# A change to a kernel

A Trainium2 kernel in raw Bass. Each change is traced through the code before it is run; then its result is given, and at the end why.

## The inputs

From the reference program:

~~~python
D_MODEL = 1024
BATCH = 1
SEQ = 512
DEPTH = 1
MIX_WIDTH = D_MODEL
SSM_WIDTH = MIX_WIDTH // 2
ATTN_WIDTH = MIX_WIDTH - SSM_WIDTH
SSM_GROUP = 16
SSM_GROUPS = SSM_WIDTH // SSM_GROUP
SSM_STATE = 64
HEAD_DIM = 64
N_HEADS = ATTN_WIDTH // HEAD_DIM
IDX_HEADS = 8
IDX_DIM = 64
TOPK_MAX = 256
QBLOCK = 32
NUM_BUCKETS = 32
MAX_DISTANCE = 128
EPS = 1e-6
DT_MIN = 1e-3
DT_MAX = 1e-1
SPLITS = (SSM_WIDTH, SSM_WIDTH, ATTN_WIDTH, ATTN_WIDTH, ATTN_WIDTH, ATTN_WIDTH,
          IDX_HEADS * IDX_DIM, IDX_DIM, IDX_HEADS)
IN_WIDTH = 2 * SSM_WIDTH + 4 * ATTN_WIDTH + IDX_HEADS * IDX_DIM + IDX_DIM + IDX_HEADS
RET_HEADS = 4
RET_DK = 128
RET_DV = 256
RET_CHUNK = 128
GLA_HEADS = 4
GLA_DK = 128
GLA_DV = 256
GLA_RANK = 16
GLA_TAU = 16.0
GLA_LOG_GATE_MIN = -1.0
GLA_CHUNK = 64
SWA_Q_HEADS = 16
SWA_KV_HEADS = 4
SWA_HEAD_DIM = 64
SWA_WINDOW = 128
N_BRANCH = 3
BRANCH_WIDTH = RET_HEADS * RET_DV
D_FF = -(-8 * D_MODEL // (3 * 256)) * 256
NORM_EPS = 1e-6
GN_EPS = 1e-5
def setup_inputs(seed=0):
    out = dict(first_inputs(seed))
    for name, value in second_inputs(seed + 1).items():
        if name != "x":
            out[name + "_2"] = value
    return out
def setup_inputs(seed=0):
    import zlib
    import numpy as np
    out = dict(_drawn_inputs(seed))
    spreads = {}
    factors = {'rel_bias': 2.826,
     'norm_g': 4.743,
     'b_ada': 7.967,
     'q_gain': 8.0,
     'k_gain': 8.0,
     'a_re': 64.0,
     'a_im': 64.0,
     'log_dt': 64.0,
     'b_re': 64.0,
     'b_im': 64.0,
     'c_re': 64.0,
     'c_im': 64.0,
     'b_glu': 64.0,
     'ret_norm_b_2': 18.232,
     'attn_sinks_2': 51.139,
     'norm_mix_post_2': 4.848,
     'ret_norm_w_2': 7.289,
     'gla_w_alpha2_2': 3.169,
     'gla_b_alpha_2': 8.0,
     'gla_norm_w_2': 6.835,
     'norm_ffn_pre_2': 3.573,
     'norm_ffn_post_2': 4.953}
    for name, (base, spread) in spreads.items():
        noise = np.random.default_rng([zlib.crc32(name.encode()), seed]).standard_normal(out[name].shape)
        drawn = base * np.exp(spread * noise) if base else spread * noise
        out[name] = __import__('jax').numpy.asarray(drawn.astype(out[name].dtype))
    for name, factor in factors.items():
        out[name] = (out[name] * factor).astype(out[name].dtype)
    return out
~~~

## The kernel

This version passes the check below. Parts that the changes do not touch are left out, as marked.

~~~python
from contextlib import ExitStack
import numpy as np
import concourse.bass as bass
from concourse import mybir
P = 128
SEQ = 512
D = 1024
KT = D // P
TT = SEQ // P
WC = 256
EPS_RMS = 1e-6
EPS_GN = 1e-5
# ... lines 13 to 16 left out
HEADS = 8
# ... lines 18 to 21 left out
D_FF = 2816
FT = D_FF // P
# ... lines 24 to 30 left out
VEC = {}
# ... lines 32 to 36 left out
def _cols(name, c0, n, kt=KT, row0=0):
# ... lines 38 to 86 left out
ACT_TILES = [("norm0", 8), ("z", 4), ("y", 8), ("norm1", 8), ("y2", 16),
             ("y0", 8), ("y1", 8), ("merged", 8), ("norm2", 8), ("f", FT)]
# ... lines 89 to 103 left out
def plan():
    groups, tiles = {}, []
    g = s = raw = 0
    for name, ts in STAGES:
        groups[name] = []
        if name in RAW_STAGES:
            for t in ts:
                tiles.append(("raw", raw, t))
                groups[name].append((len(tiles) - 1, raw))
                raw += 1
            continue
        per = TILES_PER_GROUP.get(name, 1)
        for i in range(0, len(ts), per):
            groups[name].append(Group(g, [t[2] for t in ts[i:i + per]], s))
            for t in ts[i:i + per]:
                tiles.append(("split", s, t))
                s += 1
            g += 1
    return groups, tiles
def hybrid_blocks(nc, wstream, xT, vecs, consts, head_rows, onehot, rel_bias, ssm_vec, ssm_b, ssm_c, d_skip,
# ... lines 124 to 126 left out
    G, STREAM = plan()
    SPLIT_TILES = sum(kind == "split" for kind, _, _ in STREAM)
    SPLIT_AT = [i for i, (kind, _, _) in enumerate(STREAM) if kind == "split"]
# ... lines 130 to 134 left out
    with ctx:
# ... lines 136 to 145 left out
        def sem(name):
            return ctx.enter_context(nc.semaphore(name))
# ... lines 148 to 156 left out
        ones = sb("ones", [P, P])
# ... lines 158 to 168 left out
        tval = sb("tval", [P, 2, SEQ])
        sqb = sb("sqb", [P, 2, SEQ])
        sgb = sb("sgb", [P, 2, SEQ])
# ... lines 172 to 179 left out
        (h_hi, h_lo, win_re, win_im, bb_re, bb_im, b_re, b_im, c_re, c_im, sv, pw_re, pw_im, tmp, btab, mrow, grow, silu_g, silu_w,
         down, xr, xa, xb, ga_, gb_, bias, merged,
# ... lines 182 to 184 left out
         gq, gk, gv, kdT, ebl, ga, al2, rst, la, lb, eb, kd, am, st, mo, w_wide, g_hi, g_lo) = placed(
            (H0, "h_hi", [P, KT, SEQ], f32r), (H0 + 16 * K, "h_lo", [P, KT, SEQ], f32r),
            (F0 + 16 * K, "win_re", [P, PAIRS, P], f32), (F0 + 24 * K, "win_im", [P, PAIRS, P], f32),
            *[(F0 + 82 * K + i * K, n, [P, PAIRS, GCH], f32)
              for i, n in enumerate(("bb_re", "bb_im", "b_re", "b_im", "c_re", "c_im"))],
# ... lines 190 to 195 left out
            (H0, "down", [P, KT, SEQ], f32),
            (X0, "xr", [P, KT, SEQ], f32),
            *[(X0 + 4 * K * i, n, [P, PAIRS, CHUNKS], f32) for i, n in enumerate(("xa", "xb", "ga_", "gb_"))],
# ... lines 199 to 201 left out
            (F0, "f_hi", [P, FT, SEQ], f32r), (F0 + 44 * K, "f_lo", [P, FT, SEQ], f32r),
# ... lines 203 to 223 left out
            *[(F0 + (64 + 2 * i) * K, n, [GCH if n in ("ga", "al2") else P, SEQ], f32)
              for i, n in enumerate(("ga", "al2", "rst", "la", "lb", "eb", "kd"))],
# ... lines 226 to 228 left out
        flat = tval[:, :, :].rearrange("p a n -> p (a n)")
        oh, rb, dsk = flat[0:32, 0:BIAS_LEN], flat[0:32, 640:640 + HEADS], small[0:GCH, 32:32 + GROUPS]
        bank = [ctx.enter_context(nc.psum_tensor(f"bank{i}", [P, SEQ], f32)) for i in range(8)]
# ... lines 232 to 240 left out
        sq_ready, sq_used, presum_ready = sem("sq_ready"), sem("sq_used"), sem("presum_ready")
        root_ready, rstd_ready = sem("root_ready"), sem("rstd_ready")
        dve_step, act_step, pool_step = sem("dve_step"), sem("act_step"), sem("pool_step")
        in_small, in_cst, in_ssm, in_b, in_c = (sem("in_small"), sem("in_cst"), sem("in_ssm"), sem("in_b"), sem("in_c"))
        in_x, consts_set, norm_spread = [sem(f"in_x{i}") for i in range(4)], sem("consts_set"), sem("norm_spread")
# ... lines 246 to 261 left out
        rel_psum, relu_ready, rel_used = sem("rel_psum"), sem("relu_ready"), sem("rel_used")
        lg_psum, lg_ready, p_exp, p_norm = sem("lg_psum"), sem("lg_ready"), sem("p_exp"), sem("p_norm")
        lg_read, pt_psum, pt_ready, pv_psum, pv_read = sem("lg_read"), sem("pt_psum"), sem("pt_ready"), sem("pv_psum"), sem("pv_read")
        gain_high, gain_low = sem("gain_high"), sem("gain_low")
        x_reload, x1_done, x1_stored, x1_back = sem("x_reload"), sem("x1_done"), sem("x1_stored"), sem("x1_back")
        sc_psum, a_ready, o_psum, o_copied = sem("sc_psum"), sem("a_ready"), sem("o_psum"), sem("o_copied")
        gate_ready = sem("gate_ready")
        on_ready, dec_loaded = sem("on_ready"), sem("dec_loaded")
        hst_ready, hroot_ready, ot_ready, ot_psum = sem("hst_ready"), sem("hroot_ready"), sem("ot_ready"), sem("ot_psum")
        gz_psum, gz_ready, gsp_ready, gb_ready, gexp_ready = sem("gz_psum"), sem("gz_ready"), sem("gsp_ready"), sem("gb_ready"), sem("gexp_ready")
# ... lines 272 to 279 stand in the diff
        PRESUM = ("norm0", "norm1", "post1", "norm2", "post2")
        SQ0, ROOT = {}, {}
        for i, name in enumerate(STATS):
            SQ0[name] = sum(sizes[n] for n in STATS[:i])
            ROOT[name] = i
        def v(name, m):
            a, _ = VEC[name]
            return vec[:, a + m:a + m + 1]
        def done(name, i, b=2):
            return 2 * G[name][i].g + b
# ... lines 290 to 299 left out
        HALF = SEQ // 2
        def hi_of(s):
            return w_wide[:, :, :] if s in WIDE else w_hi[:, s % 2]
        def end_bank(t, half):
            return bank_of(2 * G["ffn_down"][3].g + 2 * t + half)
# ... lines 305 to 307 left out
        def end_cols(t):
            return slice(t * HALF, t * HALF + HALF)
# ... lines 310 to 331 left out
        def stat_bank(name):
            return bank[4 if name == "norm2" else STAT_BANK.get(name[:3], 4)]
# ... lines 334 to 339 left out
        by_token = sqb[:, :, :].rearrange("p a (t c) -> p (a t) c", c=256)
# ... lines 341 to 350 left out
        def prob(i, qt):
            return (sgb, sqb)[i // 2 % 2][:, i % 2, 0:P * (qt + 1)]
        SIG, n_sig = {}, 0
        for name, n in (("glu", 4), ("merge2", 8), ("ret_g", 8), ("merge0", 8), ("gla_g", 8),
                        ("merge1", 8), ("ffn_up", FT)):
# ... lines 356 to 368 left out
        def _(sp):
# ... lines 370 to 372 left out
            for i in range(4):
                sp.dma_start(xr[:, 2 * i:2 * i + 2, :], xT[:, 2 * i:2 * i + 2, :]).then_inc(in_x[i], 16)
            sp.dma_start(cst[:, :], consts).then_inc(in_cst, 16)
            for i, (kind, n, (_, _, kt, _)) in enumerate(STREAM):
# ... lines 377 to 382 left out
                if kind == "split" and n == G["out1"][1].s:
                    sp.wait_ge(lg_ready, 32)
                    sp.dma_start(xr[:, :, :], xT).then_inc(x_reload, 16)
# ... lines 386 to 391 left out
                if i == 8:
# ... lines 393 to 395 left out
                    continue
                sp.dma_start(w_raw[:, i % RAW_SLOTS, 0:kt, :],
                             wstream[i][:, 0:kt * WC].rearrange("p (t c) -> p t c", c=WC)
                             ).then_inc(raw_loaded[i % RAW_SLOTS], 16)
            sp.wait_ge(x1_stored, 16)
            for t in range(2):
                for m in range(KT):
                    sp.wait_ge(out_ready, KT * t + m + 1)
                    sp.dma_start(outT[:, m, end_cols(t)], down[:, m, end_cols(t)]).then_inc(out_stored, 16)
            sp.wait_ge(out_stored, 16 * 2 * KT)
        @block.gpsimd
        def _(pool):
            pool.memset(silu_w[:, :, :], 0.0).then_inc(silu_zero, 1)
            pool.memset(ones[:, :], 1.0).then_inc(consts_set, 1)
# ... lines 410 to 428 left out
            pool.dma_start(sgb[0:HEADS, 0, :], head_rows).then_inc(heads_loaded, 16)
# ... lines 430 to 444 left out
            pool.dma_start(x1_dram, xr[:, :, :].rearrange("p t n -> p (t n)")).then_inc(x1_stored, 16)
# ... lines 446 to 450 left out
            pool.dma_start(xr[:, :, :].rearrange("p t n -> p (t n)"), x1_dram).then_inc(x1_back, 16)
            pool.wait_ge(x1_back, 16)
        @block.tensor
        def _(pe):
            def mm(out, lhsT, rhs, start, stop):
                return pe.matmul(out, lhsT, rhs, start=start, stop=stop)
            def gemm_half(gr, half, kind, hi, lo, k0=0, permuted=False, need=None, count=1, counts=None,
                          ready=act_low, fill=None, quarters=None):
                kt, s = gr.kts[0], gr.s
# ... lines 460 to 465 left out
                if kind == "fm":
                    c = slice(half * P, half * P + P)
                    out = bank[bk][:, :]
                    for k in range(kt):
# ... lines 470 to 557 left out
            def stats_of(name, lhsT, m0, m1):
                n, s0, r = sizes[name], SQ0[name], ROOT[name]
                if r and m0 == 0:
                    pe.wait_ge(root_ready, r)
                for m in range(m0, m1):
                    pe.wait_ge(sq_ready, s0 + m + 1)
                    mm(stat_bank(name)[:, :], lhsT, sqb[:, (s0 + m) % 2, :], m == 0, m == n - 1)\
                        .then_inc(sq_used, 1)
# ... lines 566 to 573 left out
            def last_stats(name):
                for m in (6, 7):
                    pe.wait_ge(sq_ready, SQ0[name] + m + 1)
                    if name == "post1":
# ... lines 578 to 580 left out
                        ins.then_inc(sq_used, 1)
                        continue
                    mm(stat_bank(name)[:, :], ones[:, :], sqb[:, m % 2, :], False, m == 7).then_inc(sq_used, 1)
# ... lines 584 to 593 left out
            for i in range(8):
                ada_groups("ada_shift_scale", i, silu_w, bank[4 + i // 2][:, i % 2 * WC:i % 2 * WC + WC])
                if i == 2:
# ... lines 597 to 600 left out
                    ins.then_inc(norm_spread, 1)
# ... lines 602 to 605 left out
                if i == 0:
# ... lines 607 to 609 left out
                    ins.then_inc(sq_used, 1)
# ... lines 611 to 648 left out
            def query_stats(c):
                s0 = SQ0["q"]
                if c == 0:
                    pe.wait_ge(mod_ready, 4)
                pe.wait_ge(sq_ready, s0 + c + 1)
# ... lines 654 to 656 left out
                ins.then_inc(sq_used, 1)
            def key_stats(c):
                s0 = SQ0["k"]
                pe.wait_ge(sq_ready, s0 + c + 1)
# ... lines 661 to 663 left out
                ins.then_inc(sq_used, 1)
# ... lines 665 to 823 left out
            def swa_logits(n):
# ... lines 825 to 829 left out
                for i in range(2):
                    for r in range(2):
                        rows = slice(64 * r, 64 * r + 64)
# ... lines 833 to 915 left out
            for w, gr in enumerate(G["ret_g"]):
# ... lines 917 to 931 left out
            for h, gr in enumerate(G["gla_v"]):
# ... lines 933 to 941 left out
            def chunk_states(h, n0, n1):
                for n in range(n0, n1):
                    pr = slice((n % 2) * 64, (n % 2) * 64 + 64)
# ... lines 945 to 953 left out
            for h in range(4):
# ... lines 955 to 965 left out
                for e in range(2):
# ... lines 967 to 969 left out
                    for n in range(max(4 * e, 1), 4 * e + 4):
                        rows = slice(n % 2 * 64, n % 2 * 64 + 64)
# ... lines 972 to 985 left out
            for i, gr in enumerate(G["merge1"]):
# ... lines 987 to 990 left out
            for w, gr in enumerate(G["out2"]):
# ... lines 992 to 996 left out
            mm(stat_bank("post1")[:, :], ones[:, :], rstd[:, :], True, True).then_inc(norm_spread, 1)
# ... lines 998 to 1004 left out
            for k in range(KT):
                pe.wait_ge(act_low, AT["norm2"] + k + 1)
                for gr, half, wh, wl in wide:
                    out, c = bank[pbanks(gr)[half]][:, :], slice(half * P, half * P + P)
                    mm(out, wh[:, k, c], h_hi[:, k, :], k == 0, False)
                    mm(out, wh[:, k, c], h_lo[:, k, :], False, False)
                    ins = mm(out, wl[:, k, c], h_hi[:, k, :], False, k == KT - 1)
                    if k == KT - 1:
                        ins.then_inc(group_done, 1)
            gemm_half(G["ffn_up"][1], 1, "fm", h_hi, h_lo)
            pe.wait_ge(presum_ready, PRESUM.index("norm2") + 1)
            mm(stat_bank("norm2")[:, :], ones[:, :], rstd[:, :], True, True).then_inc(sq_used, 1)
            for gr in G["ffn_up"][2:]:
# ... lines 1018 to 1037 stand in the diff
            gr = G["ffn_down"][3]
            for t in range(2):
                for half in range(2):
                    pe.wait_ge(bank_free[end_bank(t, half)], end_uses(t, half))
                for j, kt in enumerate(gr.kts):
                    wh, wl = hi_of(gr.s + j), w_low_of(gr.s + j)
                    pe.wait_ge(w_low, gr.s + j + 1)
                    for half in range(2):
                        c = slice(half * P, half * P + P)
                        out = bank[end_bank(t, half)][:, 0:HALF]
                        for k in range(kt):
                            a = KT * j + k
                            pe.wait_ge(act_low, AT["f"] + a + 1)
                            mm(out, wh[:, k, c], f_hi[:, a, end_cols(t)], a == 0, False)
                            mm(out, wh[:, k, c], f_lo[:, a, end_cols(t)], False, False)
# ... lines 1053 to 1061 stand in the diff
            steps = 0
            def settle(ins):
                nonlocal steps
                steps += 1
                ins.then_inc(act_step, 1)
                act.wait_ge(act_step, steps)
            def split_high(s):
                if s >= SPLIT_TILES:
                    return
                i = SPLIT_AT[s]
                kt = STREAM[i][2][2]
# ... lines 1073 to 1078 left out
                act.copy(hi_of(s)[:, 0:kt, :], w_raw[:, i % RAW_SLOTS, 0:kt, :]).then_inc(w_high, 1)
# ... lines 1080 to 1082 left out
            def high(a, dst, src=None):
                act.wait_ge(act_val, a + 1)
                act.copy(dst, tval[:, a % 2, :] if src is None else src).then_inc(act_high, 1)
            def square(name, m, src):
                i = SQ0[name] + m
                if i >= 2:
                    act.wait_ge(sq_used, i - 1)
                act.activation(sqb[:, i % 2, :], src, ACT.Square).then_inc(sq_ready, 1)
            def root_of(name, n, e=0):
                act.wait_ge(sq_used, SQ0[name] + sizes[name])
                if ROOT[name]:
                    act.wait_ge(rstd_ready, ROOT[name])
                act.activation(root[:, :], stat_bank(name)[:, :], ACT.Sqrt, bias=eps[:, e:e + 1],
                               scale=1.0 / n).then_inc(root_ready, 1)
# ... lines 1097 to 1109 left out
            settle(act.activation(btab[:, 0:320], bank[4][0:HEADS, 0:320], ACT.Copy, scale=-1.0))
            act.activation(btab[:, 320:640], bank[5][0:HEADS, 0:320], ACT.Copy, scale=-1.0).then_inc(bias_copied, 1)
            act.wait_ge(consts_set, 3)
            def input_high(m0, m1):
                for m in range(m0, m1):
                    act.wait_ge(act_val, AT["norm0"] + m + 1)
                    act.activation(h_hi[:, m, :], tval[:, m % 2, :], ACT.Identity,
# ... lines 1117 to 1120 left out
            for m in range(KT):
                act.wait_ge(in_x[m // 2], 16)
                square("norm0", m, xr[:, m, :])
            sqrt_table()
            act.wait_ge(sq_used, SQ0["norm0"] + KT)
            act.activation(nroot, bank[3][:, 0:TT], ACT.Sqrt, bias=eps[:, 0:1], scale=1.0 / D).then_inc(root_ready, 1)
            settle(act.activation(warm[:, :], eps[:, 0:1], ACT.Sin))
            modulation_row(0)
            def half_turn(x, turn):
                settle(act.activation(x, turn, ACT.Sin, scale=-0.5 * TURN))
            def sine(x):
                act.activation(x, x, ACT.Sin, scale=-TURN)
            def cosine(x):
                settle(act.activation(x, x, ACT.Square, scale=2.0 ** 0.5))
                return act.activation(x, x, ACT.Identity, scale=-1.0, bias=ones[:, 0:1])
# ... lines 1136 to 1146 left out
            def evacuate(gr, half, dst, scale=1.0):
                bk = pbanks(gr)[half]
                act.wait_ge(group_done, 2 * gr.g + half + 1)
                act.activation(dst, bank[bk][:, :], ACT.Copy, scale=scale).then_inc(bank_free[bk], 1)
# ... lines 1151 to 1161 left out
            act.activation(sqb[64:64 + HEADS, 0, :], bank[bk[0]][64:64 + HEADS, :], ACT.Copy,
                           scale=float(HEADS) ** -0.5).then_inc(wi_row, 1)
# ... lines 1164 to 1167 left out
            for w, gr in enumerate(G["q_idx"]):
# ... lines 1169 to 1172 left out
            for w, gr in enumerate(G["ssm_u"]):
# ... lines 1174 to 1192 left out
            def relus(i0, i1):
                for i in range(i0, i1):
# ... lines 1195 to 1198 left out
                    act.activation(sgb[:, i % 2, 0:P * (qt + 1)], bank[REL_BANKS[i % 4]][:, 0:P * (qt + 1)],
                                   ACT.Relu).then_inc(relu_ready, 1)
            def head_chunk(name, m, dst):
# ... lines 1202 to 1206 left out
                act.wait_ge(sq_ready, SQ0[name] + m + 1)
# ... lines 1208 to 1215 left out
            act.activation(toep[:, :, :], ones[:, 0:1, None].to_broadcast([P, GROUPS, P]), ACT.Copy, scale=0.0)\
               .then_inc(toep_zero, 1)
            act.wait_ge(sq_used, SQ0["q"] + 4)
            act.wait_ge(rstd_ready, ROOT["q"])
            act.activation(stat[:, 4, :], bank[4][:, 0:32], ACT.Sqrt, bias=eps[:, 0:1],
                           scale=1.0 / 64).then_inc(root_ready, 1)
# ... lines 1222 to 1224 left out
            for half in range(2):
                for i, (dst, bk) in enumerate(((ga_, 4 + half), (gb_, 6 + half))):
# ... lines 1227 to 1241 left out
            act.wait_ge(sq_used, SQ0["k"] + 4)
            act.wait_ge(rstd_ready, ROOT["k"])
            act.activation(stat[:, 0, :], bank[3][:, 0:32], ACT.Sqrt, bias=eps[:, 0:1],
                           scale=1.0 / 64).then_inc(root_ready, 1)
            for w, gr in enumerate(G["v"]):
                if w == 0:
# ... lines 1248 to 1251 left out
                    continue
# ... lines 1253 to 1331 left out
            def attn_high(qt):
                a = y_attn(qt)
                act.wait_ge(act_val, a + 1)
                act.copy(y_hi[:, 4:8, qt * P:qt * P + P],
                         tval[:, a % 2, :].rearrange("p (c q) -> p c q", q=P)).then_inc(act_high, 1)
# ... lines 1337 to 1388 left out
            def gate(gr, half, func, at, m):
# ... lines 1390 to 1392 left out
                act.activation(sgb[:, m % 2, :], bank[bk][:, :], func).then_inc(bank_free[bk], 1)
# ... lines 1394 to 1473 left out
            def head_kept(h, e):
                act.wait_ge(ot_psum, 2 * h + e + 1)
                act.activation(on[:, 2 * h + e, :], bank[TURN_BANK][:, :], ACT.Identity, scale=v("ret_w", 2 * h + e),
# ... lines 1477 to 1505 left out
            for h, gr in enumerate(G["gla_v"]):
# ... lines 1507 to 1509 left out
                settle(act.activation(lb[:, :], lb[:, :], ACT.Exp, scale=-1.0))
# ... lines 1511 to 1513 left out
                act.activation(la[:, :], lb[:, :], ACT.Exp, scale=-1.0).then_inc(gexp_ready, 1)
# ... lines 1515 to 1519 left out
            for h in range(4):
# ... lines 1521 to 1528 left out
                act.activation(hroot[:, :, None], bn[:, :, 0:1], ACT.Sqrt, bias=eps[:, 0:1], scale=1.0 / 256)\
                   .then_inc(hroot_ready, 1)
                merge_gate(0, 4 * h + 2)
                for e in range(2):
                    act.wait_ge(ot_psum, 8 + 2 * h + e + 1)
                    act.activation(on[:, 2 * h + e, :], bank[GO_BANKS[e]][:, :], ACT.Identity,
                                   scale=v("gla_w", 2 * h + e)).then_inc(on_ready, 1)
            gated("gla_g", 1)
            for i, gr in enumerate(G["merge1"]):
# ... lines 1538 to 1546 left out
            for w, gr in enumerate(G["out2"]):
                ahead(gr)
                if w == 3:
# ... lines 1550 to 1553 left out
                    continue
# ... lines 1555 to 1561 left out
            act.wait_ge(sq_used, SQ0["post1"] + KT)
            act.activation(nroot, stat_bank("post1")[:, 0:TT], ACT.Sqrt, bias=eps[:, 0:1], scale=1.0 / D)\
               .then_inc(root_ready, 1)
            act.wait_ge(group_done, done("out2", 3))
            for m in range(KT):
                act.wait_ge(x2_ready, m + 1)
                act.activation(h_hi[:, m, :], xr[:, m, :], ACT.Identity, scale=v("norm_ffn_pre", m)).then_inc(act_high, 1)
                act.activation(mo[:, m, :], xr[:, m, :], ACT.Square).then_inc(sq_ready, 1)
            ahead(G["ffn_up"][1])
            root_of("norm2", D)
            for i, gr in enumerate(G["ffn_up"]):
                if i == 0 or i > 2:
                    ahead(G["ffn_up"][max(i, 2)])
                if i % 2 == 0:
                    for half in range(2):
                        m = i + half
                        act.wait_ge(gate_ready, m + 1)
                        act.activation(sgb[:, m % 2, :], sgb[:, m % 2, :], ACT.Silu).then_inc(sig_ready, 1)
# ... lines 1580 to 1583 left out
            for w, gr in enumerate(G["ffn_down"]):
                ahead(gr)
                if w == 3:
                    continue
                bk = pbanks(gr)[0]
                act.wait_ge(group_done, 2 * gr.g + 1)
                act.copy(down[:, 2 * w, :], bank[bk][:, :]).then_inc(bank_free[bk], 1)
                act.wait_ge(bank_free[bk], freed(gr, 0))
                square("post2", 2 * w, down[:, 2 * w, :])
                act.wait_ge(dn_ready, w + 1)
                square("post2", 2 * w + 1, down[:, 2 * w + 1, :])
            for t in range(2):
                c, s0 = end_cols(t), SQ0["post2"] + 6 + 2 * t
                for half in range(2):
                    act.wait_ge(end_done, 2 * t + half + 1)
                    act.wait_ge(sq_used, s0 + half - 1)
                    act.activation(sqb[:, half, c], bank[end_bank(t, half)][:, 0:HALF], ACT.Square).then_inc(sq_ready, 1)
                act.wait_ge(sq_used, s0 + 2)
# ... lines 1602 to 1607 stand in the diff
            def settle(ins):
                nonlocal steps
                steps += 1
                ins.then_inc(dve_step, 1)
                dve.wait_ge(dve_step, steps)
            def tt(out, a, b, op):
                settle(dve.tensor_tensor(out, a, b, op))
            def ts(out, a, s1, s2, op0, op1=None):
                settle(dve.tensor_scalar(out, a, s1, s2, op0, op1) if op1 is not None
# ... lines 1617 to 1619 left out
            def cmul(o, a, b, t, negative=False):
# ... lines 1621 to 1627 left out
                else:
                    tt(o[1], o[1], t, ALU.add)
            def exponential(out, x, t):
                n, f, p = sv[:, t, :], sv[:, t + 1, :], sv[:, t + 2, :]
                ts(out, x, -87.0, 88.0, ALU.max, ALU.min)
                ts(n, out, 1.4426950408889634, 12582912.0, ALU.mult, ALU.add)
                ts(n, n, 12582912.0, None, ALU.subtract)
                stt(f, n, -0.693359375, out, ALU.mult, ALU.add)
                stt(f, n, 2.12194440e-4, f, ALU.mult, ALU.add)
                ts(p, f, 1.0 / 40320, None, ALU.mult)
                for c in (1.0 / 5040, 1.0 / 720, 1.0 / 120, 1.0 / 24, 1.0 / 6, 0.5, 1.0):
                    stt(p, p, c, f, ALU.add, ALU.mult)
                ts(p, p, 1.0, None, ALU.add)
                ts(f.bitcast(i32), n, 127.0, None, ALU.add)
                ts(f.bitcast(i32), f.bitcast(i32), 23, None, ALU.logical_shift_left)
                tt(out, p, f, ALU.mult)
            def split_low(s):
# ... lines 1645 to 1647 left out
                kt = STREAM[i][2][2]
# ... lines 1649 to 1653 left out
                dve.tensor_tensor(w_low_of(s)[:, 0:kt, :], w_raw[:, i % RAW_SLOTS, 0:kt, :],
                                  hi_of(s)[:, 0:kt, :].bitcast(f32), ALU.subtract).then_inc(w_low, 1)
            def split_low_part(s, part):
# ... lines 1657 to 1659 left out
                ks = slice(2 * part, 2 * part + 2)
# ... lines 1661 to 1667 left out
            def new_val(a):
                if a >= 2:
                    dve.wait_ge(act_low, a - 1)
                return tval[:, a % 2, :]
            def low(a, dst, hi, src=None):
                dve.wait_ge(act_high, a + 1)
                dve.tensor_tensor(dst, tval[:, a % 2, :] if src is None else src, hi.bitcast(f32),
# ... lines 1675 to 1679 left out
            def norm(name, src, gain, shift=None):
                rstd_of(name)
                for m in range(KT + 1):
                    if m < KT:
# ... lines 1684 to 1688 left out
                        else:
                            stt(t, src[:, m, :], gain(m), rstd[:, :], ALU.mult, ALU.mult)
                            dve.tensor_scalar(t, t, shift(m), None, ALU.add).then_inc(act_val, 1)
# ... lines 1692 to 1697 left out
            dve.wait_ge(sq_ready, 2)
            dve.tensor_tensor(rstd[:, :], sqb[:, 0, :], sqb[:, 1, :], ALU.add).then_inc(sq_used, 2)
            for m in range(2, KT):
                dve.wait_ge(sq_ready, m + 1)
                dve.wait_ge(sq_used, m)
                dve.tensor_tensor(rstd[:, :], rstd[:, :], sqb[:, m % 2, :], ALU.add)\
                   .then_inc(sq_used if m < KT - 1 else presum_ready, 1)
# ... lines 1705 to 1709 left out
            ts(turns, im, 0.15915494309189535, 12582912.0, ALU.mult, ALU.add)
            ts(turns, turns, 12582912.0, None, ALU.subtract)
            stt(arg, turns, -6.28125, im, ALU.mult, ALU.add)
            stt(arg, turns, -1.9350051879882812e-3, arg, ALU.mult, ALU.add)
            stt(arg, turns, -3.0199159819e-7, arg, ALU.mult, ALU.add)
# ... lines 1715 to 1718 left out
            def below_turn(out, tmp_, counts, by):
                tt(out, counts, by, ALU.mult)
                ts(tmp_, out, ROUNDER, None, ALU.add)
# ... lines 1722 to 1724 left out
            def step_turns():
                shape = [P, STEPS, PAIRS]
                ts(turn, arg, 0.15915494309189535, None, ALU.mult)
                below_turn(pw_im[:, 1:STEPS + 1, :], pw_re[:, 1:STEPS + 1, :],
                           step_count[:, :, None].to_broadcast(shape), turn[:, None, :].to_broadcast(shape))
                settle(dve.tensor_copy(mags[:, 0, :], mag))
                tt(mags[:, 1, :], mag, mag, ALU.mult)
                tt(mags[:, 2:4, :], mags[:, 0:2, :], mags[:, 1:2, :].to_broadcast([P, 2, PAIRS]), ALU.mult)
                tt(mags[:, 4:8, :], mags[:, 0:4, :], mags[:, 3:4, :].to_broadcast([P, 4, PAIRS]), ALU.mult)
# ... lines 1734 to 1736 left out
            def chunk_turns():
                shape = [P, PAIRS, CHUNKS]
                below_turn(sin_t[:, :, :], cos_t[:, :, :], chunk_count[:, None, :].to_broadcast(shape),
                           turn[:, :, None].to_broadcast(shape))
            def step_factors():
# ... lines 1742 to 1747 left out
                tt(den, den, t0, ALU.add)
# ... lines 1749 to 1751 left out
                tt(fre, fre, t0, ALU.add)
# ... lines 1753 to 1757 left out
            def over_c(x):
                return x[:, :, None].to_broadcast([P, PAIRS, GCH])
# ... lines 1760 to 1764 left out
            def input_rows(half):
                js = slice(8 * half, 8 * half + 8)
                shape = [P, 8, STEPS, GCH]
                tw = tmp[:, 0:1024].rearrange("p (j t c) -> p j t c", j=8, t=STEPS)
                def power(x, t0, t1, n):
                    return x[:, t0:t1, js].rearrange("p t j -> p j t")[:, :, :, None]\
                        .to_broadcast([P, 8, n, GCH])
                cmul(tuple(w[:, js, :].rearrange("p j (t c) -> p j t c", c=GCH) for w in (win_re, win_im)),
                     tuple(x[:, js, None, :].to_broadcast(shape) for x in (bb_re, bb_im)),
                     (power(pw_re, 0, STEPS, STEPS), power(pw_im, 0, STEPS, STEPS)), tw)
            def output_rows(q0, q1):
                n = STEPS + 1
                for q in range(q0, q1):
                    js = slice(4 * q, 4 * q + 4)
# ... lines 1779 to 1781 left out
                    ca, cb = (x[:, js, None, :].to_broadcast([P, 4, n, GCH]) for x in (c_re, c_im))
                    wa, wb = (x[:, :, js].rearrange("p t j -> p j t")[:, :, :, None].to_broadcast([P, 4, n, GCH])
# ... lines 1784 to 1796 left out
            dve.tensor_tensor(rstd[:, :].rearrange("p (t c) -> p t c", c=P),
                              ident[:, None, :].to_broadcast([P, TT, P]),
                              nrstd[:, :, None].to_broadcast([P, TT, P]), ALU.mult).then_inc(rstd_ready, 1)
# ... lines 1800 to 1808 left out
            dve.wait_ge(norm_spread, 1)
# ... lines 1810 to 1871 left out
            for i in range(32):
# ... lines 1873 to 1878 left out
                else:
                    dve.scalar_tensor_tensor(out=score[:, qt, 0:w], in0=sgb[:, i % 2, 0:w],
                                             scalar=wi[:, qt, h:h + 1], in1=score[:, qt, 0:w],
                                             op0=ALU.mult, op1=ALU.add).then_inc(rel_used, 1)
# ... lines 1883 to 1925 left out
            dve.tensor_tensor(strip[:, :, 0:GCH], strip[:, :, 0:GCH], diag, ALU.add).then_inc(strip_ready, 1)
# ... lines 1927 to 1964 left out
            def masked_logits(i):
# ... lines 1966 to 1971 left out
                dve.scalar_tensor_tensor(out=s, in0=bank[LG_BANKS[i % 2]][:, 0:w],
                                         scalar=stat[:, 5, i:i + 1],
                                         in1=bias[:, h, SEQ - w:SEQ], op0=ALU.mult, op1=ALU.add).then_inc(lg_read, 1)
# ... lines 1975 to 2044 left out
            def presum(name, w):
                first = SQ0[name] + 2 * w
                dve.wait_ge(sq_ready, first + 2)
                if w == 0:
                    dve.tensor_tensor(rstd[:, :], sqb[:, 0, :], sqb[:, 1, :], ALU.add).then_inc(sq_used, 2)
                else:
                    for e in range(2):
                        dve.tensor_tensor(rstd[:, :], rstd[:, :], sqb[:, e, :], ALU.add).then_inc(sq_used, 1)
                        dve.wait_ge(sq_used, first + e + 1)
                dve.wait_ge(sq_used, first + 2)
                if w == 2:
                    dve.nop().then_inc(presum_ready, 1)
            for w, gr in enumerate(G["out1"]):
# ... lines 2058 to 2060 left out
                for half in range(2):
# ... lines 2062 to 2064 left out
                    dve.scalar_tensor_tensor(out=xr[:, m, :], in0=bank[bk][:, :], scalar=modv[:, 16 + m:17 + m],
                                             in1=xr[:, m, :], op0=ALU.mult, op1=ALU.add).then_inc(x1_done, 1)
# ... lines 2067 to 2116 left out
            def gated(name, n, on0):
                for w, gr in enumerate(G[name]):
                    ahead(gr)
                    for half in range(2):
# ... lines 2121 to 2125 left out
                        dve.tensor_tensor(t, on[:, m, :], sgb[:, m % 2, :], ALU.mult).then_inc(act_val, 1)
# ... lines 2127 to 2155 left out
            def window_logits(n):
# ... lines 2157 to 2162 left out
                for r in range(2):
                    for i in range(2):
                        slope = float(np.float32(2.0 ** (-8.0 * (8 * p + 4 * r + 2 * hf + i + 1) / 16)))
                        dve.scalar_tensor_tensor(out=lg[:, n % 2, 2 * r + i, 0:w], in0=swa_dist[:, 256 - w:256],
                                                 scalar=-slope, in1=bank[SL_BANKS[r]][:, i * 256:i * 256 + w],
                                                 op0=ALU.mult, op1=ALU.add).then_inc(lg_read, 1)
                dve.wait_ge(lg_read, 32 + 4 * n + 4)
                mx, nmx, dsink = sst[:, 0, c:c + 4], sst[:, 1, c:c + 4], sst[:, 3, c:c + 4]
                s0 = VEC["sinks"][0] + 8 * p + 4 * hf
# ... lines 2172 to 2174 left out
                dve.tensor_tensor(dsink, vec[:, s0:s0 + 4], mx, ALU.subtract).then_inc(lg_ready, 1)
# ... lines 2176 to 2249 left out
            for h, gr in enumerate(G["gla_v"]):
                dve.wait_ge(gz_psum, h + 1)
                dve.tensor_scalar(la[:, :], bank[GZ_BANK][:, :], v("gla_b", h), None, ALU.add).then_inc(gz_ready, 1)
# ... lines 2253 to 2256 left out
                dve.tensor_tensor_scan(lb[:, :], rst[:, :], la[:, :], 0.0, ALU.mult, ALU.add).then_inc(gb_ready, 1)
# ... lines 2258 to 2265 left out
                dve.tensor_tensor(kd[:, :].rearrange(chunks, c=GLA_CHUNK),
                                  gk[:, h, :].rearrange(chunks, c=GLA_CHUNK),
                                  ends.to_broadcast([P, SEQ // GLA_CHUNK, GLA_CHUNK]), ALU.mult).then_inc(gkd_ready, 1)
# ... lines 2269 to 2271 left out
            def state_steps(h, n0, n1):
                dve.wait_ge(kv_psum, 2 * h + (1 if n0 == 0 else 2))
                for n in range(n0, n1):
                    if n == 0:
                        ins = dve.tensor_copy(st[:, 0, :], kv_tile(0))
                    else:
                        ins = dve.scalar_tensor_tensor(out=st[:, n, :], in0=st[:, n - 1, :],
                                                       scalar=ebl[:, h, n:n + 1], in1=kv_tile(n),
                                                       op0=ALU.mult, op1=ALU.add)
                    ins.then_inc(kv_read, 1)
                    dve.wait_ge(kv_read, 7 * h + n + 1)
            for h in range(4):
# ... lines 2284 to 2290 left out
                dve.tensor_tensor(am[:, :, :], bank[GS_BANK][:, :].rearrange("p (t c) -> p t c", c=P),
                                  gla_mask[:, None, :].to_broadcast([P, TT, P]), ALU.mult).then_inc(a_ready, 1)
# ... lines 2293 to 2309 left out
            for w, gr in enumerate(G["out2"]):
# ... lines 2311 to 2318 left out
            def spread_tokens(t0, t1):
                settle(dve.reciprocal(nrstd[:, t0:t1], nroot[:, t0:t1]))
                n = t1 - t0
                dve.tensor_tensor(rstd[:, t0 * P:t1 * P].rearrange("p (t c) -> p t c", c=P),
                                  ident[:, None, :].to_broadcast([P, n, P]),
                                  nrstd[:, t0:t1, None].to_broadcast([P, n, P]), ALU.mult).then_inc(rstd_ready, 1)
# ... lines 2325 to 2332 left out
            def wide_low(m):
                dve.wait_ge(act_high, AT["norm2"] + m + 1)
                dve.scalar_tensor_tensor(out=h_lo[:, m, :], in0=xr[:, m, :], scalar=v("norm_ffn_pre", m),
                                         in1=h_hi[:, m, :].bitcast(f32), op0=ALU.mult, op1=ALU.subtract)\
                    .then_inc(act_low, 1)
            for m in range(KT):
                if m == 0:
                    dve.wait_ge(norm_spread, 2)
                stt(sgb[:, m % 2, :], mo[:, m, :], v("norm_mix_post", m), stat_bank("post1")[:, :], ALU.mult, ALU.mult)
                dve.tensor_tensor(xr[:, m, :], xr[:, m, :], sgb[:, m % 2, :], ALU.add).then_inc(x2_ready, 1)
# ... lines 2343 to 2348 left out
            dve.wait_ge(sq_ready, SQ0["norm2"] + 8)
            for m in range(1, KT):
                dve.tensor_tensor(rstd[:, :], mo[:, 0, :] if m == 1 else rstd[:, :], mo[:, m, :], ALU.add)\
                   .then_inc(sq_used, 1)
                dve.wait_ge(sq_used, SQ0["norm2"] + m)
# ... lines 2354 to 2356 left out
            for i, gr in enumerate(G["ffn_up"]):
                if i == 0 or i > 2:
                    ahead(G["ffn_up"][max(i, 2)])
                if i % 2 == 0:
                    for half in range(2):
                        bk = pbanks(gr)[half]
                        dve.wait_ge(group_done, 2 * gr.g + half + 1)
                        dve.tensor_tensor(sgb[:, half, :], bank[bk][:, :], rstd[:, :], ALU.mult).then_inc(gate_ready, 1)
                        dve.wait_ge(gate_ready, i + half + 1)
                        dve.nop().then_inc(bank_free[bk], 1)
                    continue
                for half in range(2):
# ... lines 2369 to 2376 left out
                    dve.tensor_tensor(t, t, sgb[:, m % 2, :], ALU.mult).then_inc(act_val, 1)
                    dve.wait_ge(act_val, a + 1)
                for half in range(2):
                    m = i - 1 + half
                    low(AT["f"] + m, f_lo[:, m, :], f_hi[:, m, :])
            for w, gr in enumerate(G["ffn_down"]):
                if w:
                    presum("post2", w - 1)
                ahead(gr)
# ... lines 2386 to 2396 stand in the diff
                for m in range(KT):
                    stt(sgb[:, m % 2, c], down[:, m, c], v("norm_ffn_post", m), stat_bank("post2")[:, HALF:SEQ], ALU.mult, ALU.mult)
                    dve.tensor_tensor(down[:, m, c], xr[:, m, c], sgb[:, m % 2, c], ALU.add).then_inc(out_ready, 1)
def shape_constants():
    q, s = np.arange(P)[:, None], np.arange(P)[None, :]
    k2 = np.arange(256)[None, :]
    dist = P + q - k2
    cst = np.concatenate([
        np.eye(P), np.where(s <= q, 0.0, NEG_MASKED),
# ... lines 2406 to 2420 left out
def lay_out(inputs):
# ... lines 2422 to 2436 left out
    for i, (name, row0, kt, cols) in enumerate(TILES):
        at = 0
        for c0, n in cols:
            ws[i, :, 0:kt, at:at + n] = mats[name][row0:row0 + kt * P, c0:c0 + n].reshape(kt, P, n).transpose(1, 0, 2)
            at += n
    index_tile = [i for i, (name, _, _, cols) in enumerate(TILES) if sum(n for _, n in cols) == N_IDX][0]
# ... lines 2443 to 2480 left out
~~~

## The check

Each version is built for the chip and then run in the instruction-level simulator with its race detector on. The run must end, and the outputs must be finite and agree with the reference within bounds. A version can fail by a data race, a semaphore race, a deadlock, NaN or inf, wrong values, a read of memory that it has not written, or a refusal by the build. The simulator fills memory that was never written with NaN and refuses most reads of bytes that still belong to an earlier tile.

## Change 1, to the kernel above

~~~diff
--- before.py
+++ after.py
@@ -272,8 +272,8 @@
         gkd_ready, gkdT_psum, gkdT_ready, gla_loaded = sem("gkd_ready"), sem("gkdT_psum"), sem("gkdT_ready"), sem("gla_loaded")
         kv_psum, kv_read = sem("kv_psum"), sem("kv_read")
         merged_ready, mo_ready, x2_ready, dn_ready = sem("merged_ready"), sem("mo_ready"), sem("x2_ready"), sem("dn_ready")
-        end_done = sem("end_done")
-        y_tile, out_ready, out_stored = sem("y_tile"), sem("out_ready"), sem("out_stored")
+        end_done, end_gain = sem("end_done"), sem("end_gain")
+        out_ready, out_stored, pair_ready = sem("out_ready"), sem("out_stored"), sem("pair_ready")
         block = ctx.enter_context(nc.Block())
         STATS = ["norm0", "q", "k", "norm1", "post1", "norm2", "post2"]
         sizes = {"norm0": 8, "q": 4, "k": 4, "norm1": 8, "norm2": 8, "post1": 8, "post2": 8}
@@ -1018,20 +1018,20 @@
                 gemm(gr, "fm", h_hi, h_lo)
             for gr in G["ffn_down"][:3]:
                 gemm_long(gr, f_hi, f_lo, AT["f"])
-            def end_stats(t):
-                s0 = SQ0["post2"] + 6 + 2 * t
+            def end_tiles(t):
+                return [(stat_bank("post2")[:, i:i + 1], slice(i * P, i * P + P)) for i in (2 * t, 2 * t + 1)]
+            def end_presum(t):
                 pe.wait_ge(root_ready, ROOT["post2"] + t)
                 pe.wait_ge(presum_ready, PRESUM.index("post2") + 1)
                 if t:
                     pe.wait_ge(out_ready, KT)
-                tiles = [(stat_bank("post2")[:, i:i + 1], slice(i * P, i * P + P)) for i in (2 * t, 2 * t + 1)]
-                for i, (out, c) in enumerate(tiles):
+                for i, (out, c) in enumerate(end_tiles(t)):
                     mm(out, rstd[:, c], ones[:, 0:1], i == 0, False)
-                for half in range(2):
-                    pe.wait_ge(sq_ready, s0 + half + 1)
-                    for i, (out, c) in enumerate(tiles):
-                        ins = mm(out, sqb[:, half, c], ones[:, 0:1], False, half == 1 and i == 1)
-                    ins.then_inc(sq_used, 1)
+            def end_square(t, half):
+                pe.wait_ge(sq_ready, SQ0["post2"] + 6 + 2 * t + half + 1)
+                for i, (out, c) in enumerate(end_tiles(t)):
+                    ins = mm(out, sqb[:, half, c], ones[:, 0:1], False, half == 1 and i == 1)
+                ins.then_inc(sq_used, 1)
             def end_spread(t):
                 pe.wait_ge(rstd_ready, ROOT["post2"] + t + 1)
                 mm(stat_bank("post2")[:, HALF:SEQ], ones[:, :], rstd[:, end_cols(t)], True, True).then_inc(norm_spread, 1)
@@ -1053,9 +1053,16 @@
                             ins = mm(out, wl[:, k, c], f_hi[:, a, end_cols(t)], False, a == FT - 1)
                         if j == 2:
                             ins.then_inc(end_done, 1)
-                        if t and j == 0:
-                            (end_stats if half == 0 else end_spread)(0)
-            end_stats(1)
+                            if t and half == 1 and j == 2 and k == kt - 2:
+                                end_presum(1)
+                                end_square(1, 0)
+                        if t and j == 0 and half == 0:
+                            end_presum(0)
+                            end_square(0, 0)
+                            end_square(0, 1)
+                        if t and j == 0 and half == 1:
+                            end_spread(0)
+            end_square(1, 1)
             end_spread(1)
         @block.scalar
         def _(act):
@@ -1602,6 +1609,11 @@
                 act.wait_ge(rstd_ready, ROOT["post2"] + t)
                 act.activation(nroot[:, 2 * t:2 * t + 2], stat_bank("post2")[:, 2 * t:2 * t + 2], ACT.Sqrt,
                                bias=eps[:, 0:1], scale=1.0 / D).then_inc(root_ready, 1)
+                if t == 0:
+                    for m in range(6):
+                        ins = act.activation(down[:, m, end_cols(1)], down[:, m, end_cols(1)], ACT.Identity,
+                                             scale=v("norm_ffn_post", m))
+                    ins.then_inc(end_gain, 1)
         @block.vector
         def _(dve):
             steps = 0
@@ -2386,11 +2398,28 @@
                 if w < 3:
                     evacuate(gr, down[:, 2 * w + 1, :])
                     dve.nop().then_inc(dn_ready, 1)
+            def by_pair(n):
+                return sgb[:, n % 2, :].rearrange("p (m q) -> p m q", m=2)
             for t in range(2):
                 c = end_cols(t)
                 dve.wait_ge(root_ready, ROOT["post2"] + t + 1)
                 spread_tokens(2 * t, 2 * t + 2)
                 dve.wait_ge(end_done, 2 * t + 2)
+                if t:
+                    for half in range(2):
+                        settle(dve.tensor_scalar(down[:, 6 + half, c], bank[end_bank(t, half)][:, 0:HALF],
+                                                 v("norm_ffn_post", 6 + half), None, ALU.mult))
+                    dve.wait_ge(end_gain, 1)
+                    dve.wait_ge(norm_spread, 4)
+                    spread = stat_bank("post2")[:, None, HALF:SEQ].to_broadcast([P, 2, HALF])
+                    for n in range(5):
+                        if n < 4:
+                            dve.tensor_tensor(by_pair(n), down[:, 2 * n:2 * n + 2, c], spread, ALU.mult).then_inc(pair_ready, 1)
+                        if n:
+                            dve.wait_ge(pair_ready, n)
+                            dve.tensor_tensor(down[:, 2 * n - 2:2 * n, c], xr[:, 2 * n - 2:2 * n, c], by_pair(n - 1),
+                                              ALU.add).then_inc(out_ready, 2)
+                    continue
                 for half in range(2):
                     settle(dve.tensor_copy(down[:, 6 + half, c], bank[end_bank(t, half)][:, 0:HALF]))
                 dve.wait_ge(norm_spread, 3 + t)
~~~

### Trace

1. The hunks in order.
 - Semaphores: `y_tile` goes; `end_gain` and `pair_ready` come in.
 - PE helpers: `end_stats(t)` becomes `end_tiles(t)`, `end_presum(t)` and `end_square(t, half)`. They touch `stat_bank("post2")` columns 2t and 2t+1, `rstd`, `sqb`, `sq_ready`, `sq_used`, `root_ready`, `presum_ready` and `out_ready`.
 - PE final group: the calls move inside the t/j/half loops, and the trailing `end_stats(1)` becomes `end_square(1, 1)`.
 - ACT: after the t = 0 root, six in-place scalings of `down[:, 0..5, 256:512]`, then `end_gain`.
 - DVE: a separate t = 1 tail with two-tile ops through `sgb`, `pair_ready`, and `out_ready` raised by 2.

2. Semaphores. `y_tile` has no use in any printed line; the omitted lines cannot be judged. `pair_ready` and `end_gain` each have one incrementing engine, DVE and ACT.

3. PE at t = 0. With t = 0 every new condition (`if t and ...`) is false. `end_done` rises once per half at j = 2, reaching 2. ACT needs `2 * t + half + 1`, which is 1 and 2. This closes.

4. PE at t = 1, j = 0. After half 0 come `end_presum(0)`, `end_square(0, 0)` and `end_square(0, 1)`.
 - Let S = `SQ0["post2"]`. The old order was presum matmuls, then square 0, then square 1, and it is kept. The waits are `sq_ready` S+7 and S+8.
 - `sq_used` stands at S+6 after the DVE `presum` calls: w = 0 adds 2, w = 1 adds 2, w = 2 adds 2. The two squares bring it to S+8.
 - ACT at t = 0 waits `sq_used, s0 + 2` = S+8. Met. After half 1 comes `end_spread(0)`, which waits `rstd_ready`; DVE raises it in `spread_tokens(0, 2)`. This closes.

5. PE at t = 1, j = 2. D_FF is 2816, so FT = 22 and `a = KT * j + k` with the stop at `a == FT - 1` gives kt = 6 for j = 2.
 - Question: when is `if t and half == 1 and j == 2 and k == kt - 2:` evaluated? It follows `ins.then_inc(end_done, 1)` at that line's indentation, inside `if j == 2:`. That `if` stands outside `for k in range(kt):`, because `end_done` must rise once per half for the counts of step 3.
 - So the test runs after the k loop has ended, with k = kt - 1 = 5. It asks for k == 4.
 - For half 0 the `half == 1` term fails. For half 1 the k term fails. The condition is never true when the Python program is built.
 - `end_presum(1)` and `end_square(1, 0)` are therefore never emitted. No other printed call makes them.

6. What is left for t = 1 on PE is `end_square(1, 1)` and `end_spread(1)`.
 - ACT at t = 1 has s0 = S+8. For half 0 it waits `end_done` 3 and `sq_used` ≥ S+7, met at S+8; `sq_ready` becomes S+9. For half 1 it waits `end_done` 4 and `sq_used` ≥ S+8, met; `sq_ready` becomes S+10.
 - PE `end_square(1, 1)` waits `sq_ready` ≥ S+6+2+1+1 = S+10. Met. It issues two matmuls with start False and raises `sq_used` by one, to S+9.
 - ACT then stands at `act.wait_ge(sq_used, s0 + 2)` = S+10. No instruction remains that can raise `sq_used` from S+9: the PE missed exactly the increment of `end_square(1, 0)`, and the DVE increments end with `presum`.
 - ACT never issues the second `nroot` activation, so `root_ready` stops short. DVE waits `root_ready, ROOT["post2"] + 2` before `spread_tokens(2, 4)`, so `rstd_ready` stops short. PE waits in `end_spread(1)` on `rstd_ready, ROOT["post2"] + 2`. SP waits `out_ready` 9 and up. All four stand still.

7. Could something fail earlier? Dropping `end_presum(1)` also drops `pe.wait_ge(out_ready, KT)`.
 - The `end_square(1, 1)` write to columns 2 and 3 of the stat bank then has no printed wait against the DVE's t = 0 reads of `stat_bank("post2")[:, HALF:SEQ]`. The bytes differ but the bank is one. The Trainium skill's PSUM page says two engines on one bank and quadrant at once collide even at disjoint columns.
 - By time: after `end_spread(0)` PE still has j = 1 with 48 matmuls and j = 2 with 36, each 256 columns, then waits for ACT's square. DVE has sixteen 256-column ops meanwhile. Overlap is possible but not certain.
 - On the chip the written-bits do not trap: `end_spread(0)` has start True and cleared the bank's bits, so columns 2 and 3 would be overwritten with a partial sum. It is finite, and nobody reads it.

8. The ACT scalings touch `down[:, 0..5, 256:512]`. Even tiles are ACT's own, ordered by `bank_free` waits; odd ones come from DVE behind `dn_ready` ≥ 3. DVE at t = 0 uses only columns 0:256. DVE waits `end_gain` before reading the result. This closes.

9. The DVE tail at t = 1. For n = 0 to 4, multiply n goes to `by_pair(n)` and add n-1 follows after `pair_ready` ≥ n. Multiply 2 reuses slot 0 after add 0 was issued on the same in-order queue. Each product has one PSUM and one SBUF input, which is legal. `pair_ready` is 1 after multiply 0, so the wait at n = 1 is met. `down[:, 6:8]` is settled first. `out_ready` goes 8, 10, ..., 16, enough for SP's 16. This part is sound but is not reached.

10. Weighing. The missing `sq_used` increment is certain on every schedule: S+9 against a wait for S+10, with the other engines behind it. The stat-bank overlap of step 7 depends on timing and is the lesser candidate. The forecast is a run that stops with ACT, DVE, PE and SP all waiting.

Verdict before the run: it deadlocks (chance of passing: 2 in 100).

### Result

The version failed with a data race.

~~~text
PsumBankConflict: PSUM bank conflict (core 0): PE WRITE(bank4) and the earlier DVE READ(bank4) both use PSUM bank 4, partitions 0-31, and nothing orders them: the earlier instruction is DVE instruction #1290 and engine PE is only synchronized with DVE instructions through #1273.
Prior Instruction I-13518 : DVE TensorScalarPtr out=[dt.float32@sgb_set+512:[[1024, 128], [1, 256]]] in=[dt.float32@down_set+3584:[[4096, 128], [1, 256]], dt.float32@vec_set+105:[[122, 128], [1, 1]], dt.float32@bank4_set+256:[[512, 128], [1, 256]]] op0=AluOpType.mult reverse0=False op1=AluOpType.mult reverse1=False apply_transpose=False is_tensor_scalar_addr=False is_scalar_tensor_tensor=True is_tensor_tensor_scan=False negate_second_output=False  update:S[dve_step]++1
Current Instruction I-8679 :  PE Matmult wait:S[sq_ready]>=50 out=[dt.float32@bank4_set+2:[[512, 128], [1, 1]]] in=[dt.float32@ones_set:[[128, 128], [1, 1]], dt.float32@sqb_set+768:[[1024, 128], [1, 128]]] start_tensor_calc=False stop_tensor_calc=False tile_size=(128, 128) tile_position=(0, 0) 
~~~

## Trying a fix

Step 7 found it, from step 5's never-true test. I-8679, waiting `sq_ready` 50, is `end_square(1, 1)` writing bank4 column 2; DVE #1290 is t = 0's m = 7 read from column 256; PE knows DVE only through #1273. The repair tried here emits `end_presum(1)` inside the k loop.

~~~diff
--- before.py
+++ after.py
@@ -1052,9 +1052,9 @@
                             mm(out, wh[:, k, c], f_lo[:, a, end_cols(t)], False, False)
                             ins = mm(out, wl[:, k, c], f_hi[:, a, end_cols(t)], False, a == FT - 1)
-                        if j == 2:
-                            ins.then_inc(end_done, 1)
                             if t and half == 1 and j == 2 and k == kt - 2:
                                 end_presum(1)
                                 end_square(1, 0)
+                        if j == 2:
+                            ins.then_inc(end_done, 1)
                         if t and j == 0 and half == 0:
                             end_presum(0)
~~~

At k = 4 of the last half PE waits `out_ready` 8 before touching bank4, then emits the missing square, so `sq_used` reaches S+10. ACT's first square needs only `end_done` 3, already raised, so no wait cycle arises. The next k rebinds `ins`, which keeps `end_done` right. The remaining risk is the DVE pair tail: its reuse of `sgb` slots rests on queue order and its PSUM broadcast has not been reached yet. A pass is likely. Chance of passing: 88 in 100.

The patched version failed with a data race.

~~~text
RaceCondition: Single-core race (core 0)
WRITE(sgb) without proper synchronization with prior op READ(sgb) which is DVE instruction #1298, but this WRITE is only synchronized with DVE instructions through #1296.
Prior Instruction I-13543 : DVE TensorTensor out=[dt.float32@down_set+256:[[4096, 128], [512, 2], [1, 256]]] in=[dt.float32@xr_set+256:[[4096, 128], [512, 2], [1, 256]], dt.float32@sgb_set:[[1024, 128], [1, 512]]] op=AluOpType.add  update:S[out_ready]+=2
Current Instruction I-13544 : DVE TensorTensor out=[dt.float32@sgb_set:[[1024, 128], [1, 512]]] in=[dt.float32@down_set+2304:[[4096, 128], [512, 2], [1, 256]], dt.float32@bank4_set+256:[[512, 128], [0, 2], [1, 256]]] op=AluOpType.mult  update:S[pair_ready]++1
~~~

### A second try, on top of the first

The bank4 fault is gone; its repair holds, and a second fault that it hid now shows. The message is about `sgb` slot 0. The prior op, DVE #1298, is the add at n = 1, reading `by_pair(0)` and raising `out_ready` by 2. I-13544 is the multiply at n = 2, with `down` offset 2304 = 4 * 512 + 256, writing `by_pair(2)`, the same slot. The only waits there are on `pair_ready`, which count multiplies: `pair_ready` 1 covers #1296, while #1298 is an add. Step 9 wrongly relied on queue order. Multiply 3 has the same slip against add 1. Before multiply n, add n-2 must be known finished: `out_ready` 8 + 2(n-1), so 10 and 12. Waiting on the count that the adds already raise needs no new semaphore.

~~~diff
--- before.py
+++ after.py
@@ -2414,4 +2414,6 @@
                     spread = stat_bank("post2")[:, None, HALF:SEQ].to_broadcast([P, 2, HALF])
                     for n in range(5):
+                        if n > 1:
+                            dve.wait_ge(out_ready, KT + 2 * n - 2)
                         if n < 4:
                             dve.tensor_tensor(by_pair(n), down[:, 2 * n:2 * n + 2, c], spread, ALU.mult).then_inc(pair_ready, 1)
~~~

Add 0 raises `out_ready` to 10 before the n = 2 wait, add 1 to 12 before n = 3, and add 2 to 14 before n = 4, so every wait is for an earlier DVE op and cannot deadlock. Both slot reuses are closed, and add 3 also follows add 2. Multiplies 0 and 1 stand behind settled ops. SP's waits up to 16 remain satisfiable. What remains is a wrong value or a store-side fault, neither visible in the printed lines. Chance of passing: 91 in 100.

The patched version passed the check.

Both patches cure. The first restores the two lost calls; the runs confirm that bank4 is then ordered, and the passing run that the counts close. The second orders each reuse of an `sgb` slot behind the add that reads it. Its wait at n = 4 is more than needed, since no multiply follows. No run tested the second hunk alone, and the patched version was not run on a chip.

## Why change 1 failed

The deciding rule is in the first message and on the Trainium skill's PSUM page: two engines on one bank and quadrant must be ordered, even at different columns. In the passing kernel `end_stats(1)` held `pe.wait_ge(out_ready, KT)`, which put PE's t = 1 writes to the statistics bank behind DVE's t = 0 reads.

The second fault has its own rule: a compute instruction may write a slot again only after the slot's last reader is known to have finished, also on one engine. In the kernel before the change each t = 1 `stt` was settled, and that wait also covered the add before it, so a slot was two ops clear before its reuse.

A chip is harmed by the first fault: an overlap collides, by the PSUM page. Whatever the timing, ACT waits for `sq_used` 50 while only 49 arrive, so it would hang (not run).

The trace in hindsight. Steps 5 and 6 found the two calls that are never built, and step 7 the lost wait and the shared bank. The error is in step 10, "depends on timing and is the lesser candidate", drawn from the time estimate of step 7. It judged the conflict by estimated time, although the check reports accesses that "nothing orders". The printed waits showed this: after `end_spread(0)` and up to the writes of `end_square(1, 1)`, PE waits on no increment that follows a DVE read of t = 0. They also showed what comes first: `end_square(1, 1)` must run before `sq_used` can stop at 49. The deadlock is real in the code but was not reached.

Step 9 was wrong too. It closed the reuse of the slot by multiply 2 with "issued on the same in-order queue", but issue order does not show that add 0 has finished reading. The second run reported exactly this pair, once the first patch let it reach those lines, and the patched version passed with a wait there.

To carry over. When a call moves under a condition, check at which loop level the condition is evaluated, and list the waits inside the call that vanish if it never runs. Where a PSUM access thereby loses its only ordering wait and is issued before the standstill, forecast the bank conflict ahead of the deadlock. For every slot that a compute instruction writes again, name the wait or explicit drain that shows its last reader finished; queue order on one engine does not show it.
